# A change to a kernel

A Trainium2 kernel in raw Bass. Each change is traced through the code before it is run; then its result is given, and at the end why.

## The inputs

From the reference program:

~~~python
D_MODEL = 1024
BATCH = 1
SEQ = 256
DEPTH = 2
EPS = 1e-6
CHUNK = 128
RET_HEADS = 4
RET_DK = 256
RET_DV = 512
RET_QK = RET_HEADS * RET_DK
RET_V = RET_HEADS * RET_DV
ROPE_BASE = 10000.0
SSD_INNER = 2 * D_MODEL
SSD_HEADDIM = 64
SSD_HEADS = SSD_INNER // SSD_HEADDIM
SSD_GROUPS = 4
SSD_HPG = SSD_HEADS // SSD_GROUPS
SSD_STATE = 128
SSD_CONV = 4
SSD_BC = SSD_GROUPS * SSD_STATE
SSD_CONV_CH = SSD_INNER + 2 * SSD_BC
D_FF = -(-8 * D_MODEL // (3 * 256)) * 256
IN_SIZES = (RET_QK, RET_QK, RET_V, RET_V, SSD_INNER, SSD_CONV_CH, SSD_HEADS, D_MODEL, D_MODEL)
D_IN = sum(IN_SIZES)
GRID_W = 64
CTX_LEN = 256
N_HEADS = 8
Q_LORA = 256
KV_LORA = 128
QK_NOPE = 64
QK_ROPE = 32
V_HEAD = 64
ATT_WIDTH = N_HEADS * V_HEAD
ATT_SCALE = (QK_NOPE + QK_ROPE) ** -0.5
Q_BLOCK = 128
FOURIER_WIDTH = 256
POOL_WINDOWS = (2, 4, 8, 16)
POOL_GROUP = 64
POOL_WIDTH = POOL_GROUP * len(POOL_WINDOWS)
N_BRANCH = 3
PEER_HEADS = 8
N_KEYS = 128
N_EXPERTS = N_KEYS * N_KEYS
def setup_inputs(seed=0):
    out = dict(first_inputs(seed))
    for name, value in second_inputs(seed + 1).items():
        if name != "x":
            out[name + "_2"] = value
    return out
def setup_inputs(seed=0):
    import zlib
    import numpy as np
    out = dict(_drawn_inputs(seed))
    spreads = {}
    factors = {'d_skip': 4.579,
     'ssd_norm_w': 3.056,
     'ctx_2': 3.904,
     'b_mod_2': 3.782,
     'norm1_g_2': 6.611,
     'norm2_g_2': 35.968,
     'b_gate_2': 8.0,
     'q_norm_g_2': 8.0,
     'kv_norm_g_2': 8.0,
     'pool_scale_2': 8.0,
     'final_g_2': 8.335}
    for name, (base, spread) in spreads.items():
        noise = np.random.default_rng([zlib.crc32(name.encode()), seed]).standard_normal(out[name].shape)
        drawn = base * np.exp(spread * noise) if base else spread * noise
        out[name] = __import__('jax').numpy.asarray(drawn.astype(out[name].dtype))
    for name, factor in factors.items():
        out[name] = (out[name] * factor).astype(out[name].dtype)
    return out
~~~

## The kernel

This version passes the check below. Parts that the changes do not touch are left out, as marked.

~~~python
from contextlib import ExitStack
from itertools import chain, cycle
import concourse.bass as bass
from concourse import mybir
import numpy as np
P = 128
EPS = 1e-6
F32 = mybir.dt.float32
U32 = mybir.dt.uint32
ALU = mybir.AluOpType
ACT = mybir.ActivationFunctionType
AX = mybir.AxisListType
# ... lines 13 to 22 left out
def by2(ap):
    return ap.rearrange("p (a n) -> p a n", a=2)
class Arena:
    def __init__(self, base, start, size):
        self.base, self.start, self.size, self.at = base, start, size, 0
    def get(self, n, shape=None, parts=P):
        assert self.at + n <= self.size, (self.at, n, self.size)
        o = self.start + self.at
        self.at += n
        ap = self.base[0:parts, o:o + n]
        if shape is not None and len(shape) == 2:
            ap = ap.rearrange("p (a b) -> p a b", a=shape[0])
        elif shape is not None and len(shape) == 3:
            ap = ap.rearrange("p (a b c) -> p a b c", a=shape[0], b=shape[1])
        return ap
# ... lines 38 to 43 left out
        self.slot, self.ap, self.before = slot, slot.ap, slot.freed
# ... lines 45 to 48 left out
    def free(self, token):
        self.slot.freed = token
class Ring:
    def __init__(self, slots):
        self.slots, self.at = slots, 0
    def take(self):
        s = self.slots[self.at % len(self.slots)]
        self.at += 1
        return Turn(s)
# ... lines 58 to 60 left out
class Use:
    def __init__(self, bank, full=True):
        self.ap = bank.ap
        self.before = (bank.free_sem, bank.frees) if bank.frees else None
        bank.frees += 1
        self.free = (bank.free_sem, bank.frees)
        if full:
            bank.fulls += 1
            self.full = (bank.full_sem, bank.fulls)
class Banks:
    def __init__(self, banks):
        self.banks, self.at = banks, 0
    def take(self, full=True):
        b = self.banks[self.at % len(self.banks)]
        self.at += 1
        return Use(b, full)
class Rstd:
    def __init__(self, sm, n, at, mul, add, before, ss, var, done):
        self.sm, self.n, self.at, self.mul, self.add = sm, n, at, mul, add
        self.before, self.ss, self.var, self.done = before, ss, var, done
PACES = (0.8, 1.8, 1.5, 0.85, 0.46, 0.76)
A_SIZE = 27648
BIG_N = 53208
SIDE = 8300
class Plan:
    def __init__(self, nc, t, out, ctx):
        self.nc, self.t, self.out, self.ctx = nc, t, out, ctx
        self.items, self.sems, self.counts = [], {}, {}
        self.mods = nc.dram_tensor("mods", [2, 2, 6, 1024], F32, kind="Internal").ap()
        self.big = ctx.enter_context(nc.sbuf_tensor("big", [P, BIG_N], F32))
# ... lines 91 to 99 left out
        self.rows = whole.get(192, (2, 96))
        self.mcols = whole.get(192, (4, 48))
        self.gcols = whole.get(64, (8, 8))
        self.X = whole.get(2048, (2, 1024))
# ... lines 104 to 127 left out
    def tick(self, name, by=1):
        self.counts[name] = self.counts.get(name, 0) + by
        return (self.sem(name), self.counts[name])
    def put(self, kind, **args):
        self.items.append((kind, args))
    def load(self, ring, src, n):
        w = ring.take()
        w.dst, w.src = w.ap[:, 0:n], src
        return w
    def rstd_of(self, sm, at, mul, add):
        key = "a" if sm is self.small else "b"
        r = Rstd(sm, 1, at, mul, add, self.stat_end.get(key), self.tick("squares_done"), self.tick("var_done"),
                 self.tick("rstd_done"))
        self.stat_end[key] = r.var
        return r
    def rstd(self, sm, n, mul, add, apart=False):
        key = "a" if sm is self.small else "b"
        before, rs = self.stat_end.get(key), []
        for at in range(n if apart else 1):
# ... lines 147 to 150 left out
    def order(self):
        t = self.t
        rings = [Banks(self.bank[i:i + 2]) for i in (0, 2, 4, 6)]
        self.pa, self.py, self.pa2, self.pb = rings
        self.px, self.ps = Banks(self.bank[0:6]), Banks(self.bank[6:8])
        self.put("consts")
        ar = Arena(self.big, self.A0, BIG_N - self.A0)
        self.wx = [Slot(ar.get(2048), self.sem(f"wx{i}")) for i in range(5)]
# ... lines 159 to 188 left out
                yield step
    def x_stream(self, ar):
        yield from self.first_block()
        yield "alone"
# ... lines 193 to 198 stand in the diff
                                   [side.get(2048) for _ in range(3 if l else 4)], side if l else None)
    def context_stream(self):
        ar = Arena(self.big, self.B0, BIG_N - self.B0)
        few = [Slot(ar.get(2048), self.sem(f"wb{i}")) for i in range(2)]
        mark = ar.at
        yield from self.modulation(self.pb, few, ar)
        ar.at = mark
# ... lines 206 to 210 left out
    def context_keys(self):
        ar = Arena(self.big, BIG_N - SIDE, SIDE)
        hT = ar.get(2048, (8, 256))
        mark = ar.at
        h = ar.get(2048, (2, 1024))
        hT_ok = yield from self.modulate(self.ps, self.smallb, self.C, 1, 1, 0, h, hT, self.side_ok)
        ar.at = mark
        self.ctx_kv_ok = yield from self.apart_keys_values(self.ps, Ring(self.wx), self.smallb, ar, 1, hT, hT_ok,
                                                           self.KC, self.VC)
    def first_block(self):
        put, tick, t = self.put, self.tick, self.t
        sm, X = self.small, self.X
        ar = Arena(self.big, self.A0, A_SIZE)
        hT = ar.get(2048, (8, 256))
        wr = Ring([Slot(ar.get(2048), self.sem(f"wa{i}")) for i in range(3)])
        mem = [ar.get(2048) for _ in range(2)]
        tok1, tok2 = [Ring([Slot(by2(m[:, 1024 * i:1024 * i + 1024])) for i in range(2)]) for m in mem]
        wt = [Slot(m, self.sem(f"wt{i}")) for i, m in enumerate(mem)]
        area = ar.get(6144, (24, 256))
        qk, YT = area[:, 16:24, :], area[:, 0:16, :]
        MT = ar.get(2048, (8, 256))
# ... lines 232 to 240 left out
        early, late = [m.rearrange("p a b -> p (a b)")[:, 0:2048].rearrange("p (t d) -> p t d", t=2) for m in (area, MT)]
        self.x_ok = self.x_ok0 = tick("d_x", 16)
        def stats(tt, hn):
            r = self.rstd_of(sm, tt, 1.0 / 1024, EPS)
            put("row_stats", src=X[:, tt, :], dump=hn[:, tt, :], r=r, ready=self.x_ok if tt else self.x_ok0)
            return r
        def scaled(tt, hn, r):
            done = tick("rows_scaled")
            put("row_scale", src=X[:, tt, :], dst=hn[:, tt, :], by=sm[:, 8 + tt:9 + tt], r=r, done=done)
            return done
# ... lines 251 to 258 left out
        for tt in range(2):
            hT_ok = turn(tt, early, None if tt else rs[0], hs[tt], self.col[0, "nmix"])
            yield 1.5
        for l in range(2):
# ... lines 263 to 272 left out
            def begin(kind, w, u, ready=None):
                put(kind, ws=[w], w=w, u=u, hT=hT, ready=ready)
# ... lines 275 to 531 left out
            def mix_out(tt, b):
                u, two = wide.take(), ws[2 * b:2 * b + 2]
                put("mix_out", ws=[] if tt else two, two=two, u=u, MT=MT, tt=tt, ready=None if tt + b else self.mt_ok,
                    X=X[:, tt, 512 * b:512 * b + 512])
# ... lines 536 to 604 left out
        self.x_ok0 = full_rows(0, r0)
        self.first_r = stats(0, late)
        put("ffn_add", us=us[2:4], X=X[:, 1, :])
        self.x_ok = us[3].free
        self.x_ok = full_rows(1, stats(1, late))
        yield 10
    def modulation(self, banks, few, ar):
        put, tick, t = self.put, self.tick, self.t
        c2, c3 = ar.get(16), ar.get(16)
        bm = Ring([Slot(ar.get(512), self.sem(f"d_bm{i}")) for i in range(2)])
        wr = Ring([Slot(ap, self.sem(f"wm{i}")) for i, ap in enumerate([w.ap for w in few] + [ar.get(2048) for _ in range(5)])])
# ... lines 616 to 662 left out
        self.c_ok, self.b_free = u.free, [u.free]
        put("mods_stored", ready=self.mods_ok)
    def mix_phase(self, banks, wr, sm, ar, l, X, vec, rope_on):
        hT = ar.get(2048, (8, 256))
# ... lines 667 to 671 left out
        mark = ar.at
        h = ar.get(2048, (2, 1024))
        hT_ok = yield from self.modulate(banks, sm, X, l, vec, 0, h, hT)
        ar.at = mark
        yield from self.mixer(banks, wr, sm, ar, l, hT, hT_ok, X, vec, rope_on, cs)
    c_ok = first_r = None
    def modulate(self, banks, sm, X, l, vec, which, h, hT, room=None):
        put, tick = self.put, self.tick
        r0, self.first_r = (None, self.first_r) if vec else (self.first_r, None)
        rs = [r0 or self.rstd_of(sm, 0, 1.0 / 1024, EPS), self.rstd_of(sm, 1, 1.0 / 1024, EPS)]
        ready = self.c_ok if vec else self.x_ok
        for tt in range(1 if r0 else 0, 2):
            put("row_stats", src=X[:, tt, :], dump=h[:, tt, :], r=rs[tt], ready=ready, room=room)
        yield 3
        done = [tick("rows_scaled"), tick("rows_scaled_v")]
# ... lines 687 to 689 left out
        gain, shift = self.gcols[:, 4 * l + 2 * vec + which // 3, :], self.mcols[:, 2 * l + vec, 8 * which:8 * which + 8]
        for tt in range(2):
# ... lines 692 to 702 left out
        put, tick, t = self.put, self.tick, self.t
        gb, sc, sh = memory
# ... lines 705 to 709 left out
        full = (self.sem(lane), self.counts[lane])
        def rows(turned):
            put("mod_gain", gb=gb, sc=sc, loaded=full)
            yield 1.3
            for tt in range(2):
                done = tick("mod_rows")
                put("mod_row", h=h[:, tt, :], gain=sc, sh=sh, ready=turned, done=done)
                yield 2.5
            return done
# ... lines 719 to 722 left out
        args = dict(wt=wt, hT=hT, ready=ready, n=n, u=u, tmp=tmp, r=r, scaled=[self.tick("lowrank_rows"), u.free])
# ... lines 724 to 730 left out
        parts = [banks.take() for _ in range(2)]
        args = dict(n=n, tmp=tmp, dst=dst, gcols=gcols, parts=parts, scaled=scaled)
# ... lines 733 to 735 left out
        put, tick, t = self.put, self.tick, self.t
# ... lines 737 to 765 left out
        put, tick, t = self.put, self.tick, self.t
# ... lines 767 to 786 left out
        for at in range(0, 6, 2):
# ... lines 788 to 797 left out
    def mixer(self, banks, wr, sm, ar, l, hT, hT_ok, X, vec, rope_on, cs):
        put, tick, t = self.put, self.tick, self.t
# ... lines 800 to 804 left out
        early = rope_on
# ... lines 806 to 815 left out
        mark = ar.at
# ... lines 817 to 850 left out
        Q = ar.get(2048, (8, 256), parts=96)
# ... lines 852 to 860 left out
        got = {}
# ... lines 862 to 870 left out
        turned = low["parts"][1].free
# ... lines 872 to 916 left out
        if wide:
            yield from self.beside(fill, 11, attend(), 18)
        else:
            yield from attend()
        if not wide or l == 0:
            ar.at = mark
        if not wide:
            if not early:
# ... lines 925 to 933 stand in the diff
            for b in range(3):
                if wide:
                    sgs.append(got["gate", c, b])
                else:
                    sgs.append(gate(b, c, Turn(sg_slots[b])))
# ... lines 939 to 943 left out
            mixed = tick("mixed")
            put("mix", ws=[w], us=us, srcs=((attT, 0, 4), (fT, 4, 2), (pyT, 6, 2)), sgs=sgs, ty=ty,
                MT=MT[:, 2 * c:2 * c + 2, :], done=mixed, ready=[got["aT"], got["f_ok"], got["py_ok"]] if c == 0 else [])
# ... lines 947 to 952 stand in the diff
            done = tick("token_mixed")
# ... lines 954 to 963 stand in the diff
        ar = kept or ar
        SC1 = ar.get(2048, (8, 256))
        rk = dict(cand=ar.get(256, (16, 16)), oh=ar.get(512, (32, 16)), sv=ar.get(32, (2, 16)), si=ar.get(32, (2, 16)),
                  sf=ar.get(32, (2, 16)), tp=ar.get(16).bitcast(U32), ab=ar.get(32, (2, 16)), ia=ar.get(32, (2, 16)),
                  iot=iot, iot_ok=iot_ok, l=l)
        ix_ok, gates_ok, ended = [[None] * 8 for _ in range(2)], {}, {}
        def rank(tt, h, sc, sc_ok, held=None):
            for p in range(2):
                put("rank_keys", src=sc[:, p, :], vals=rk["sv"][:, p, :], idx=rk["si"].bitcast(U32)[:, p, :],
                    ready=sc_ok if p == 0 else None)
                yield 1.8
            put("rank_pairs", tv=tvs[tt][:, h, :], rk=rk)
            yield 2.6
            ix_ok[tt][h] = tick("index_done")
            put("rank_index", rk=rk, dst=[e[:, tt, 16 * h:16 * h + 16] for e in eix], done=ix_ok[tt][h])
            if held:
                held.free(ix_ok[tt][h])
            yield 4.2
        def gates(tt, g):
# ... lines 983 to 990 left out
        scores = []
        asked = []
        def query(i, w=None):
            ws = [] if w else [self.load(wr, t["wpq"][l, i], 2048)]
            w, u, qt = w or ws[0], b2.take(), qts.take()
            w.free(u.full)
            put("peer_q", ws=ws, w=w, u=u, hT=hT, ready=hT_ok if i == 0 else None)
            asked.append((u, qt))
            ended["hT"] = u.full
        def score(i):
            u, qt = asked[i]
            v, sc = b2.take(), SC0.take()
            qt.free(v.full)
# ... lines 1004 to 1018 stand in the diff
            first = ranks(tiles=(0,))
            for i in range(9):
                if i < 8:
                    query(i)
                    yield 7
                    score(i)
# ... lines 1025 to 1031 stand in the diff
        h2 = ar.get(2048, (2, 1024))
        act, gat = ar.get(256, (2, 128)), ar.get(256, (2, 128))
        eix = [ar.get(256, (2, 128)).bitcast(U32) for _ in range(indices)]
        iot = ar.get(16)
        gl = ar.get(128 if vec else 32)
        iot_ok = tick("d_iota_c" if vec else "d_iota_x", 16)
        put("load_iota_c" if vec else "load_iota", dst=iot, done=iot_ok, before=[ready])
        mark = ar.at
        hT = ar.get(2048, (8, 256))
        keys = ar.get(2048, (16, 128))
        keys_ok = tick("d_keys_c" if vec else "d_keys_x", 16)
        put("load_keys_c" if vec else "load_keys", dst=keys, src=t["keys"][l], done=keys_ok, before=[ready])
        hT_ok = yield from self.modulate(banks, sm, X, l, vec, 3, h2, hT)
        return ar, mark, h2, act, gat, eix, gl, hT, hT_ok, keys, dict(keys=keys, keys_ok=keys_ok, iot=iot, iot_ok=iot_ok)
    def peer_c(self, banks, wr, sm, start, size, gslots, l, X):
        put, tick, t = self.put, self.tick, self.t
        got = yield from self.peer_queries(banks, sm, start, size, l, X, 1, self.c_ok, 2)
        ar, mark, h2, act, gat, eix, gl, hT, hT_ok, keys, rest = got
        m3 = ar.at
        kept = Arena(self.big, start + size - 3248, 3248)
        rows = self.modulated_rows(l, 1, 3, "norm2", h2, [ar.get(1024) for _ in range(3)], self.b_free)
        rows_ok = yield from rows(hT_ok)
        ar.at = m3
# ... lines 1055 to 1061 stand in the diff
        m5, m5_ok = wr.slots[wr.at % 2], tick("d_m5_c", 16)
        put("load_row", dst=m5.ap[:, 0:1024], src=self.mods[l, 1, 5:6, :].to_broadcast([P, 1024]), done=m5_ok, before=[m5.freed])
        assert ar.at <= size - 3248
        ar.at = mark
        free = []
# ... lines 1067 to 1070 left out
        second = ranks(tiles=(1,))
# ... lines 1072 to 1076 left out
        for n, (kind, tt, k) in enumerate(steps):
# ... lines 1078 to 1106 left out
            yield 1.5
        end = tick("peer_added")
        put("peer_add", m5=m5.ap[:, 0:1024], loaded=m5_ok, acc=h2, X=X, done=end)
        self.c_ok, self.b_free = end, [end]
# ... lines 1111 to 1147 stand in the diff
            put("load_row", dst=fw, src=t["fnorm"][1].to_broadcast([P, 1024]), done=fw_ok, before=[self.x_ok])
        by_pe = [[Use(banks.banks[2 * tt + i]) for i in range(2)] for tt in range(2)]
        pairs, free = [], []
        def more(ap, freed=None):
            s = Slot(ap, self.sem(f"pair{len(pairs)}"))
            s.count, s.freed = self.pair_counts.get(len(pairs), 0), freed
            pairs.append(s)
# ... lines 1155 to 1162 stand in the diff
            more(w.ap, w.freed)
            lent.append((w, pairs[-1]))
        lend(self.wx[3])
        lend(self.wx[4])
        for ap in places[-2:]:
            more(ap, rows_ok)
# ... lines 1169 to 1186 left out
        def rows_up(tt, rows, args):
            ok = tick("act_done")
# ... lines 1189 to 1212 left out
        at = 0
        for n, (tt, k) in enumerate(steps):
# ... lines 1215 to 1257 left out
def group(pe, o, pairs):
    n = len(pairs)
    for i, (a, b) in enumerate(pairs):
        last = pe.matmul(o, a, b, start=(i == 0), stop=(i == n - 1))
    return last
def tokens_first(pe, u, wt, hT, n=256, tiles=(0, 1)):
    o = by2(u.ap[:, 0:2 * n])
    for tt in tiles:
        last = group(pe, o[:, tt, :], [(hT[:, k, tt * P:tt * P + P], wt[:, k, 0:n]) for k in range(hT.shape[1])])
    return last
def channels_first(pe, u, wt, hT, blocks=(0, 1)):
    o = by2(u.ap)
    for i in blocks:
        last = group(pe, o[:, i, :], [(wt[:, k, i * P:i * P + P], hT[:, k, :]) for k in range(hT.shape[1])])
    return last
def turned(u, n):
    return u.ap[:, 0:n * P].rearrange("p (n t) -> p n t", n=n)
def tensor_program(pe, p):
    ident, umask, ones = p.ident, p.umask, p.ones
    def opened(u):
        if u.before:
            pe.wait_ge(*u.before)
    def k8(w):
        return w.dst.rearrange("p (k n) -> p k n", k=8)
# ... lines 1282 to 1290 left out
        for _ in range(n):
            pe.matmul(u.ap[:, 0:256], ident, p.masks, start=True, stop=True)
    def row_turn(src, us, ready, r=None, **_):
# ... lines 1294 to 1306 left out
        tokens_first(pe, u, k8(ws[0]), hT, n=32).then_inc(u.full[0], 1)
# ... lines 1308 to 1333 left out
        tokens_first(pe, u, k8(w), hT, tiles=(0,))
    def tokens_ended(w, u, hT):
        tokens_first(pe, u, k8(w), hT, tiles=(1,)).then_inc(u.full[0], 1)
# ... lines 1337 to 1342 left out
        for tt, u in enumerate(us):
# ... lines 1344 to 1355 left out
        for h, d, ok, y in ys:
# ... lines 1357 to 1397 left out
        wk = w.dst.rearrange("p (k n) -> p k n", k=16)
        opened(u)
        for ok in ready:
# ... lines 1401 to 1405 left out
        wk = w.dst.rearrange("p (k n) -> p k n", k=16)
        for ok in ready:
# ... lines 1408 to 1425 left out
        wk = by2(w.dst)
# ... lines 1427 to 1440 left out
        for i, (w, done) in enumerate(zip(three, dones)):
# ... lines 1442 to 1469 left out
    def col_turn(h, us, done, r=None, **_):
# ... lines 1471 to 1481 left out
        for ok in ready or ():
            pe.wait_ge(*ok)
        pe.wait_ge(*ws[0].full)
        tokens_first(pe, u, wt, hT, n=n).then_inc(u.full[0], 1)
    def low_turn(n, tmp, parts, scaled, **_):
        for tt, v in enumerate(parts):
# ... lines 1488 to 1509 left out
        for tt, u in enumerate(vu):
# ... lines 1511 to 1525 left out
    def att_score(q, pairs, h, u, ready, **_):
        opened(u)
        for ok in ready:
            pe.wait_ge(*ok)
# ... lines 1530 to 1545 left out
    def fourier(ws, u, ua, uf, hT, zfT, AB, **_):
# ... lines 1547 to 1551 left out
        for tt, v in enumerate(ua):
            opened(v)
            group(pe, v.ap, [(zfT[:, k, tt * P:tt * P + P], FC[:, k, :]) for k in range(2)]).then_inc(v.full[0], 1)
# ... lines 1555 to 1580 left out
    def token_gate(ws, u, hT, **_):
        channel_chunk(u, ws[0], hT)
    def mix(ws, us, srcs, ready, **_):
        wk = k8(ws[0])
        for ok in ready:
            pe.wait_ge(*ok)
        pe.wait_ge(*ws[0].full)
        for u, (src, k0, n) in zip(us, srcs):
            o = by2(u.ap)
            opened(u)
            for m in range(2):
                last = group(pe, o[:, m, :], [(wk[:, k0 + k, m * P:m * P + P], src[:, k, :]) for k in range(n)])
            last.then_inc(u.full[0], 1)
    def token_out(ws, u, MT, ready, **_):
# ... lines 1595 to 1600 stand in the diff
        channel_chunk(u, w, hT)
    def peer_scores(u, qt, keys, i, ready, keys_ok, **_):
        o = by2(u.ap)
        opened(u)
        if keys_ok:
            pe.wait_ge(*keys_ok)
        pe.wait_ge(*ready)
        for tt in range(2):
# ... lines 1609 to 1612 left out
    def up_pe(row, full, d, diag, us, k, done, **_):
# ... lines 1614 to 1623 left out
    kinds = dict(consts=consts, row_turn=row_turn, dt=dt, dt_sums=dt_sums, channels_begun=channels_begun,
                 tokens_begun=tokens_begun, branch_begun=branch_begun, conv_in=conv_in, gate_in=gate_in,
                 xs_turn=xs_turn, group_mask=group_mask, heads=heads, heads_end=heads_end, group_turn=group_turn,
                 v_in=v_in, rope_in=rope_in, scores=scores, score_v=score_v, head_turn=group_turn,
                 branch_gate=branch_gate, branch_out=branch_out, mix_out=mix_out, ffn_in=ffn_in, ffn_begun=ffn_begun, ffn_second=ffn_second,
# ... lines 1629 to 1635 stand in the diff
def vector_program(v, p):
    step_sem = p.sem("vector_step")
    steps = [0]
    def step(inst):
# ... lines 1640 to 1664 left out
    def row_stats(r, **_):
# ... lines 1666 to 1726 left out
        v.scalar_tensor_tensor(conv["dst"], h, 1.0, c, ALU.add, ALU.mult).then_inc(conv["done"][0], 1)
# ... lines 1728 to 1732 left out
        v.scalar_tensor_tensor(gate["dst"], gate["h"].ap, 1.0, by2(u.ap), ALU.add, ALU.mult).then_inc(u.free[0], 1)
# ... lines 1734 to 1755 left out
        for tt in range(2):
# ... lines 1757 to 1790 left out
        for tt, u in enumerate(yp):
# ... lines 1792 to 1842 left out
        for ok in ready:
# ... lines 1844 to 1855 left out
        src = turned(u, 4).rearrange("p b (j r) -> p r j b", j=4)[:, 0:2]
# ... lines 1857 to 1868 left out
    def row_scale_v(src, dst, by, r, done):
        v.wait_ge(*r.done)
        v.tensor_scalar(dst, src, by, None, ALU.mult).then_inc(done[0], 1)
    def col_turn_out(us, dst, gain, shift, cols_ok, **_):
        u = us[1]
        v.wait_ge(*cols_ok)
# ... lines 1875 to 1880 left out
    def low_turn_out(n, dst, gcols, parts, **_):
        for tt, u in enumerate(parts):
            v.wait_ge(*u.full)
            v.tensor_tensor(dst[:, :, tt * P:tt * P + P], turned(u, n // P), bc(gcols, P), ALU.mult).then_inc(u.free[0], 1)
# ... lines 1885 to 1900 left out
        for tt, u in enumerate(vu):
            v.wait_ge(*u.full)
            v.tensor_copy(Vv[:, tt, :], u.ap).then_inc(u.free[0], 1)
    def q_up(Q, u2, cs, rt, done, **_):
# ... lines 1905 to 1908 left out
    def load_cs(done, **_):
        v.wait_ge(*done)
    def att_score(nk, u, sm, c, rc, peak, before, **_):
# ... lines 1912 to 1919 left out
    def fourier(ua, AB, **_):
        for tt, u in enumerate(ua):
# ... lines 1922 to 1928 left out
    def mix(us, sgs, ty, MT, done, **_):
        for b, (u, (s, s_ok)) in enumerate(zip(us, sgs)):
# ... lines 1931 to 1933 left out
            v.scalar_tensor_tensor(ty if b else MT, s.ap, 1.0, by2(u.ap), ALU.add, ALU.mult).then_inc(u.free[0], 1)
# ... lines 1935 to 1937 left out
            if b == 2:
                v.tensor_tensor(MT, MT, ty, ALU.add).then_inc(done[0], 1)
                v.wait_ge(*done)
    def token_out(u, ty, m2, m2_ok, X, done, **_):
        if m2_ok:
            v.wait_ge(*m2_ok)
        v.wait_ge(*u.full)
        v.scalar_tensor_tensor(ty, by2(u.ap), 0.5, bcm(m2, 2), ALU.mult, ALU.mult).then_inc(u.free[0], 1)
# ... lines 1946 to 1951 stand in the diff
        step(v.max_index(idx[:, 0:8], vals[:, 0:8], src))
        settled()
        step(v.match_replace(src, vals[:, 0:8], src, -3.0e38))
# ... lines 1955 to 1969 left out
    def rank_index(rk, dst, done):
        ab, ia, oh, sf, iot = rk["ab"], rk["ia"], rk["oh"], rk["sf"], rk["iot"]
# ... lines 1972 to 1979 left out
        v.wait_ge(*rk["iot_ok"])
# ... lines 1981 to 2001 left out
    def gates(g3, tv, low, **_):
# ... lines 2003 to 2015 left out
    def gelu(at, u, ag, gat, cubed, **_):
# ... lines 2017 to 2034 left out
    def gelu_all_end(at, u, gat, tanh, done):
# ... lines 2036 to 2038 left out
        v.tensor_tensor(at, u, gat, ALU.mult).then_inc(done[0], 1)
# ... lines 2040 to 2044 left out
    def up(s, by, at, first, ready, chain, done):
        v.wait_ge(*ready)
        v.wait_ge(*s.full)
        if first:
            v.wait_ge(p.sem("rows_read"), rows_read[0])
            v.tensor_scalar(at, s.ap, by, None, ALU.mult).then_inc(done[0], 1)
        else:
            v.wait_ge(*chain)
            v.scalar_tensor_tensor(at, s.ap, by, at, ALU.mult, ALU.add).then_inc(done[0], 1)
# ... lines 2054 to 2076 left out
    def final(X, by, fw, r, loaded, normed, **_):
        v.wait_ge(*loaded)
        v.wait_ge(*r.done)
        v.scalar_tensor_tensor(X, X, by, fw, ALU.mult, ALU.mult).then_inc(normed[0], 1)
    kinds = dict(consts=consts, block_consts=block_consts, row_stats=row_stats, row_turn=row_turn, dt=dt, dt_sums=dt_sums,
                 conv_in=conv_in, conv_end=conv_end, gate_in=gate_in, group_mask=group_mask, heads=heads, group_gate=group_gate, group_stats=group_stats,
                 group_turn=group_turn, rope_in=rope_in, scores=scores, score_v=score_v, head_gate=head_gate,
# ... lines 2084 to 2090 stand in the diff
    for kind, args in p.items:
        if kind in kinds:
            kinds[kind](**args)
def scalar_program(s, p):
# ... lines 2095 to 2105 left out
    def row_stats(src, dump, r, ready, room=None):
        for ok in (ready, room):
            if ok:
                s.wait_ge(*ok)
        squares(r, [src], [dump])
    def row_scale(src, dst, by, r, done, ready=None):
# ... lines 2112 to 2115 left out
        s.activation(dst, src, ACT.Copy, scale=by).then_inc(done[0], 1)
# ... lines 2117 to 2141 left out
    def xs_turn(us, dst, before, **_):
        if before:
            s.wait_ge(*before)
        for u, d in zip(us, dst):
            s.wait_ge(*u.full)
            s.copy(d, turned(u, 2)).then_inc(u.free[0], 1)
# ... lines 2148 to 2181 left out
    def branch_gate(u, s=None, **_):
# ... lines 2183 to 2186 left out
        e.activation(sc.ap, by2(u.ap), ACT.Tanh, scale=0.5).then_inc(u.free[0], 1)
# ... lines 2188 to 2197 left out
    def col_turn_out(us, dst, gain, shift, cols_ok, **_):
        u = us[0]
        s.wait_ge(*cols_ok)
# ... lines 2201 to 2207 left out
    def low_rank_scale(n, u, tmp, r, scaled, **_):
# ... lines 2209 to 2211 left out
        for tt in range(2):
            s.activation(tmp[:, tt, :], o[:, tt, :], ACT.Copy, scale=r.sm[:, 8 + tt:9 + tt]).then_inc(scaled[tt][0], 1)
    def key_rope_out(u, K, **_):
        s.wait_ge(*u.full)
        s.copy(K[64:96, :, :], bcm(u.ap[64:96, 0:256], 8)).then_inc(u.free[0], 1)
    def key_roped(K, rt, turned, done, **_):
        s.wait_ge(*turned)
        s.copy(K[64:96, :, :], bcm(rt[64:96, 0, :], 8)).then_inc(done[0], 1)
    def kv_up(K, ku, at, **_):
        for j, u in enumerate(ku, at):
            s.wait_ge(*u.full)
            s.copy(K[0:64, 2 * j:2 * j + 2, :], by2(u.ap[0:64, :])).then_inc(u.free[0], 1)
    def q_up(Q, u, **_):
        s.wait_ge(*u.full)
        s.copy(Q, by2(u.ap[0:96, :])).then_inc(u.free[0], 1)
# ... lines 2227 to 2230 left out
    def att_turn(dst, u, **_):
        s.wait_ge(*u.full)
        s.copy(dst, turned(u, 4)).then_inc(u.free[0], 1)
    def att_turnp(nk, u, pt, **_):
# ... lines 2235 to 2237 left out
        s.copy(pt.ap[:, 0:nk, :], turned(u, nk)).then_inc(u.free[0], 1)
    def att_score(nk, u, p, sm, c, peak, **_):
# ... lines 2240 to 2244 left out
    def fourier(u, uf, zfT, fT, **_):
        s.wait_ge(*u.full)
        s.copy(zfT, by2(u.ap)).then_inc(u.free[0], 1)
        s.wait_ge(*uf.full)
        s.copy(fT, by2(uf.ap)).then_inc(uf.free[0], 1)
    def pool(u, zp, **_):
        s.wait_ge(*u.full)
        s.copy(zp, by2(u.ap)).then_inc(u.free[0], 1)
    def token_gate(u, bias, s=None, **_):
        sc = s
        if sc.before:
            e.wait_ge(*sc.before)
        e.wait_ge(*u.full)
        for m in range(2):
            last = e.activation(sc.ap[:, m, :], by2(u.ap)[:, m, :], ACT.Tanh, scale=0.5, bias=bias[m])
        last.then_inc(u.free[0], 1)
    def peer_q_out(u, qt, **_):
        if qt.before:
# ... lines 2263 to 2268 stand in the diff
        s.wait_ge(*u.full)
        s.copy(sc.ap.rearrange("p a b -> p (a b)"), u.ap[:, 0:256])
        s.copy(SC1[:, i, :], u.ap[:, 256:512]).then_inc(u.free[0], 1)
    def gates(g3, low, exp, **_):
        s.wait_ge(*low)
        s.activation(g3, g3, ACT.Exp).then_inc(exp[0], 1)
    def gelu(u, cubed, tanh, **_):
# ... lines 2276 to 2280 left out
    def up_pe(d, by, ready, diag, **_):
# ... lines 2282 to 2284 left out
        s.activation(d.ap, p.ident, ACT.Copy, scale=by).then_inc(diag[0], 1)
    e = s
    kinds = dict(consts=consts, row_stats=row_stats, row_scale=row_scale, dt=dt, conv_in=conv_in, conv_end=conv_end, gate_in=gate_in,
                 xs_turn=xs_turn, heads=heads, group_stats=group_stats, v_in=v_in, score_v=score_v, head_turn=head_turn,
# ... lines 2289 to 2295 stand in the diff
            kinds[kind](**args)
def gpsimd_program(g, p):
    def consts():
# ... lines 2299 to 2314 left out
    def mod_load(gb, sc, sh, srcs, loaded, before):
        for ok in before:
            g.wait_ge(*ok)
        for dst, src in zip((gb, sh, sc), srcs):
            g.dma_start(dst, src).then_inc(loaded[0], 16)
    def load_iota(dst, done, before):
        g.wait_ge(*before[0])
        g.dma_start(dst, p.t["iota16"]).then_inc(done[0], 16)
    def load_keys(dst, src, done, before):
# ... lines 2324 to 2331 left out
def sync_program(q, p):
# ... lines 2333 to 2355 left out
    def mods_stored(ready):
        for ok in ready:
            q.wait_ge(*ok)
    def mod_load(gb, sc, sh, srcs, loaded, before):
        for ok in before:
            q.wait_ge(*ok)
# ... lines 2362 to 2442 left out
def chunks(w, n=256):
    L, K, N = w.shape
# ... lines 2445 to 2524 left out
~~~

## The check

Each version is built for the chip and then run in the instruction-level simulator with its race detector on. The run must end, and the outputs must be finite and agree with the reference within bounds. A version can fail by a data race, a semaphore race, a deadlock, NaN or inf, wrong values, a read of memory that it has not written, or a refusal by the build. The simulator fills memory that was never written with NaN and refuses most reads of bytes that still belong to an earlier tile.

## Change 1, to the kernel above

~~~diff
--- before.py
+++ after.py
@@ -193,6 +193,7 @@
         for l in range(2):
             ar.at = self.xmark
             yield from self.mix_phase(self.px, Ring(self.wx), self.small, ar, l, self.X, 0, True)
+            self.wx = self.wx[4:] + self.wx[:4]
             side = Arena(self.big, BIG_N - SIDE, SIDE)
             yield from self.peer_x(self.px, self.small, self.A0 + self.xmark, BIG_N - self.A0 - self.xmark - SIDE, l,
                                    self.X, iter(()) if l else self.context_keys(),
@@ -925,9 +926,11 @@
                 zfT, AB, fT, zp, poT, pyT = mixed_buffers()
                 yield from spectral()
             sg_slots = [Slot(ar.get(512, (2, 256))) for _ in range(3)]
-        ty = ar.get(512, (2, 256))
-        MT = ar.get(2048, (8, 256))
-        m2 = ar.get(1024)
+        room = ar
+        if not vec:
+            room = Arena(self.big, BIG_N - SIDE, SIDE)
+            room.at = 4096
+        MT, m2, ty = room.get(2048, (8, 256)), room.get(1024), room.get(512, (2, 256))
         mixed = None
         for c in range(4):
             sgs = []
@@ -947,6 +950,10 @@
             yield
         m2_ok = tick("d_m2_c" if vec else "d_m2_x", 16)
         put("load_row", dst=m2, src=self.mods[l, vec, 2:3, :].to_broadcast([P, 1024]), done=m2_ok, before=[got["aT"]])
+        if not vec:
+            assert wr.at % 5 == 0 and wr.slots == self.wx, wr.at
+            self.mixed, self.tile_out = mixed, self.tiles_out(banks, wr, l, X, MT, m2, m2_ok, ty, mixed)
+            return
         for i in range(4):
             w, u = self.load(wr, t["wout"][l, i], 2048), banks.take()
             w.free(u.full)
@@ -954,10 +961,24 @@
             put("token_out", ws=[w], u=u, MT=MT, ready=None if i else mixed, ty=ty, m2=m2[:, 256 * i:256 * i + 256],
                 m2_ok=None if i else m2_ok, X=X[:, :, 256 * i:256 * i + 256], done=done)
             yield
-        if vec:
-            self.c_ok, self.b_free = done, [done]
-        else:
-            self.x_ok = done
+        self.c_ok, self.b_free = done, [done]
+    def tiles_out(self, banks, wr, l, X, MT, m2, m2_ok, ty, mixed):
+        put = self.put
+        ws = [self.load(wr, self.t["wout"][l, i], 2048) for i in range(4)]
+        def begin(tt, b):
+            u = Use(banks.banks[2 * tt + b])
+            two = ws[2 * b:2 * b + 2]
+            put("tile_begun", ws=[] if tt else two, w=two[0], u=u, MT=MT, tt=tt, ready=None if tt + b else mixed)
+            def end():
+                done = self.tick("token_mixed")
+                put("tile_out", w=two[1], u=u, MT=MT, tt=tt, ty=ty.rearrange("p a b -> p (a b)"), m2=m2[:, 512 * b:512 * b + 512],
+                    m2_ok=None if tt + b else m2_ok, X=X[:, tt, 512 * b:512 * b + 512], done=done)
+                if tt:
+                    for w in two:
+                        w.free(u.full)
+                return done
+            return end
+        return begin
     def routing(self, ar, b2, wr, sm, l, vec, hT, hT_ok, keys, keys_ok, iot, iot_ok, tvs, gat, eix, qts, GH, kept=None):
         put, tick, t = self.put, self.tick, self.t
         SC0 = Ring([Slot(ar.get(256, (2, 128))) for _ in range(3 if GH == 8 else 8)])
@@ -1004,15 +1025,34 @@
             put("peer_q_out", u=u, qt=qt)
             put("peer_scores", u=v, qt=qt, keys=keys, i=i, ready=u.free, keys_ok=keys_ok if i == 0 else None)
             put("peer_scores_out", u=v, i=i, sc=sc, SC1=SC1)
-            scores.append((sc, v.free))
+            scores.append((sc, [v.free, v.free]))
             ended["keys"] = v.full
+        def query_tile(tt, w, keys_ok):
+            u, qt = b2.take(), qts.take()
+            if not tt:
+                asked.append(None)
+            put("peer_q_tile", w=w, u=u, hT=hT[:, :, tt * P:tt * P + P], ready=hT_ok[tt])
+            if tt:
+                w.free(u.full)
+            def score_tile():
+                v, sc = b2.take(), scores[0][0] if tt else SC0.take()
+                qt.free(v.full)
+                put("peer_q_tile_out", u=u, qt=qt)
+                put("peer_scores_tile", u=v, qt=qt, keys=keys, ready=u.free, keys_ok=None if tt else keys_ok)
+                put("peer_scores_tile_out", u=v, before=None if tt else sc.before,
+                    dst=SC1[:, 0, :] if tt else sc.ap.rearrange("p a b -> p (a b)"))
+                if tt:
+                    scores[0][1].append(v.free)
+                else:
+                    scores.append((sc, [v.free]))
+            return score_tile
         def ranks(asking=None, tiles=(0, 1)):
             for tt in tiles:
                 for h in range(8):
                     while asking and len(scores) <= h:
                         next(asking)
                     sc, ok = scores[h]
-                    yield from rank(tt, h, by2(SC1[:, h, :]) if tt else sc.ap, ok, None if tt else sc)
+                    yield from rank(tt, h, by2(SC1[:, h, :]) if tt else sc.ap, ok[tt], None if tt else sc)
                     if (h + 1) % GH == 0:
                         yield from gates(tt, h // GH)
         def route():
@@ -1025,7 +1065,7 @@
                 for _ in range(4 if i else 0):
                     yield next(first)
             yield from first
-        return route, query, score, ranks, ix_ok, gates_ok, ended
+        return route, query, score, ranks, ix_ok, gates_ok, ended, query_tile
     def peer_queries(self, banks, sm, start, size, l, X, vec, ready, indices):
         put, tick, t = self.put, self.tick, self.t
         ar = Arena(self.big, start, size)
@@ -1055,7 +1095,7 @@
         qts = Ring([Slot(ar.get(512, (2, 256)))])
         qts.slots[0].freed = rows_ok
         tvs = [kept.get(128, (8, 16)) for _ in range(2)]
-        route, _, _, ranks, ix_ok, gates_ok, _ = self.routing(ar, banks, wr, sm, l, 1, hT, hT_ok, tvs=tvs, gat=gat, eix=eix,
+        route, _, _, ranks, ix_ok, gates_ok, _, _ = self.routing(ar, banks, wr, sm, l, 1, hT, hT_ok, tvs=tvs, gat=gat, eix=eix,
                                                               qts=qts, GH=8, kept=kept, **rest)
         yield from route()
         yield "pace", PACES[3]
@@ -1111,37 +1151,84 @@
     def peer_x(self, banks, sm, start, size, l, X, side, spare, last):
         put, tick, t = self.put, self.tick, self.t
         wr = Ring(self.wx[:3])
-        early = [self.load(wr, t["wpq"][l, i], 2048) for i in range(3)]
+        early = [self.load(wr, t["wpq"][l, 0], 2048)]
         put("prefetch", ws=early)
-        got = yield from self.peer_queries(banks, sm, start, size, l, X, 0, self.x_ok, 1)
-        ar, mark, h2, act, gat, eix, gl, hT, hT_ok, keys, rest = got
-        eix = eix[0]
+        ar = Arena(self.big, start, size)
+        h2 = ar.get(2048, (2, 1024))
+        act, gat, eix = ar.get(256, (2, 128)), ar.get(256, (2, 128)), ar.get(256, (2, 128)).bitcast(U32)
+        iot, gl = ar.get(16), ar.get(32)
+        hT = ar.get(2048, (8, 256))
+        keys = ar.get(2048, (16, 128))
+        iot_ok, keys_ok = tick("d_iota_x", 16), tick("d_keys_x", 16)
+        put("load_keys", dst=keys, src=t["keys"][l], done=keys_ok, before=[self.mixed])
+        put("load_iota", dst=iot, done=iot_ok, before=[self.mixed])
         ag = ar.get(32)
         both = ar.get(1024)
         qts = Ring([Slot(both[:, 512 * i:512 * i + 512].rearrange("p (a n) -> p a n", a=2)) for i in range(2)])
         tvs = [ar.get(128, (8, 16)) for _ in range(2)]
-        parts = self.routing(ar, Banks(banks.banks[4:6]), wr, sm, l, 0, hT, hT_ok, tvs=tvs, gat=gat, eix=[eix], qts=qts, GH=1, **rest)
-        _, query, score, ranks, ix_ok, gates_ok, ended = parts
+        hT_ok = []
+        parts = self.routing(ar, Banks(banks.banks[4:6]), wr, sm, l, 0, hT, hT_ok, keys=keys, keys_ok=None, iot=iot, iot_ok=iot_ok,
+                             tvs=tvs, gat=gat, eix=[eix], qts=qts, GH=1)
+        _, query, score, ranks, ix_ok, gates_ok, ended, query_tile = parts
         yield "alone"
         dgs = Ring([Slot(ar.get(128)) for _ in range(5)])
         places = [ar.get(2048) for _ in range((ar.size - ar.at) // 2048)]
+        gain, shift = self.gcols[:, 4 * l + 1, :], self.mcols[:, 2 * l, 24:32]
+        def stats(tt, ready):
+            r = self.rstd_of(sm, tt, 1.0 / 1024, EPS)
+            put("row_stats", src=X[:, tt, :], dump=h2[:, tt, :], r=r, ready=ready)
+            return r
+        def scaled(tt, r, ready):
+            done = tick("rows_scaled")
+            put("row_scale", src=X[:, tt, :], dst=h2[:, tt, :], by=sm[:, 8 + tt:9 + tt], r=r, done=done, ready=ready)
+            us = [Use(banks.banks[i]) for i in range(2)]
+            return dict(h=h2[:, tt, :], us=us, dst=hT[:, :, tt * P:(tt + 1) * P], done=done, gain=gain, shift=shift,
+                        cols_ok=self.cols_ok)
+        def turned(args):
+            put("col_turn_out", **args)
+            hT_ok.append([u.free for u in args["us"]])
+        begin = self.tile_out
+        begin(0, 0)()
+        x_ok0 = begin(0, 1)()
+        r0 = stats(0, x_ok0)
+        begin(1, 0)()
+        first = scaled(0, r0, x_ok0)
+        put("col_turn", **first)
+        turned(first)
+        end = begin(1, 1)
+        score_tile = query_tile(0, early[0], keys_ok)
+        self.x_ok = end()
+        score_tile()
+        early += [self.load(wr, t["wpq"][l, i], 2048) for i in (1, 2)]
+        put("prefetch", ws=early[1:])
         rows = self.modulated_rows(l, 0, 3, "norm2", h2, [places[-2][:, 0:1024], places[-2][:, 1024:2048], places[-1][:, 0:1024]],
                                    [self.x_ok])
         def ask():
-            for i in range(8):
+            score_tile = query_tile(1, early[0], None)
+            yield
+            score_tile()
+            yield
+            for i in range(1, 8):
                 query(i, early[i] if i < 3 else None)
                 yield
                 score(i)
                 yield
         asking = ask()
         route = ranks(asking)
-        for _ in range(3):
+        next(route)
+        second = scaled(1, stats(1, self.x_ok), self.x_ok)
+        next(route)
+        put("col_turn", **second)
+        next(route)
+        turned(second)
+        next(route)
+        for _ in range(2):
             next(asking)
-        for _ in range(6):
+        for _ in range(2):
             next(route)
-        for _ in range(7):
+        for _ in range(8):
             next(asking)
-        rows_ok = yield from rows(hT_ok)
+        rows_ok = yield from rows(hT_ok[0] + hT_ok[1])
         m5, m5_ok = both, tick("d_m5_x", 16)
         if last:
             fw, fw_ok, dump = last.get(1024), tick("d_final", 16), last.get(1024)
@@ -1155,8 +1242,8 @@
             free.append(s)
         for ap in places[:-2]:
             more(ap)
-        for ap in spare:
-            more(ap)
+        for i, ap in enumerate(spare):
+            more(ap, self.x_ok if i > 1 else None)
         brief = [] if last else pairs[-len(spare):]
         lent = []
         def lend(w):
@@ -1595,6 +1682,34 @@
         if ready:
             pe.wait_ge(*ready)
         token_chunk(u, ws[0], MT)
+    def tile_begun(w, u, MT, tt, ready, **_):
+        opened(u)
+        if ready:
+            pe.wait_ge(*ready)
+        pe.wait_ge(*w.full)
+        wk = k8(w)
+        group(pe, u.ap[:, 0:256], [(MT[:, k, tt * P:tt * P + P], wk[:, k, :]) for k in range(8)])
+    def tile_out(w, u, MT, tt, **_):
+        pe.wait_ge(*w.full)
+        wk = k8(w)
+        group(pe, u.ap[:, 256:512], [(MT[:, k, tt * P:tt * P + P], wk[:, k, :]) for k in range(8)]).then_inc(u.full[0], 1)
+    def peer_q_tile(w, u, hT, ready):
+        opened(u)
+        for ok in ready:
+            pe.wait_ge(*ok)
+        pe.wait_ge(*w.full)
+        wk = k8(w)
+        for i in range(2):
+            last = group(pe, u.ap[:, i * P:i * P + P], [(wk[:, k, i * P:i * P + P], hT[:, k, :]) for k in range(8)])
+        last.then_inc(u.full[0], 1)
+    def peer_scores_tile(u, qt, keys, ready, keys_ok):
+        opened(u)
+        if keys_ok:
+            pe.wait_ge(*keys_ok)
+        pe.wait_ge(*ready)
+        for m in range(2):
+            last = pe.matmul(u.ap[:, m * P:m * P + P], qt.ap[:, m, 0:P], keys[:, m, :], start=True, stop=True)
+        last.then_inc(u.full[0], 1)
     def peer_q(w, u, hT, ready, **_):
         for ok in ready or ():
             pe.wait_ge(*ok)
@@ -1629,7 +1744,8 @@
                  ffn_out=ffn_out, ffn_last=ffn_last, mod=mod,
                  mod_columns=mod_columns, col_turn=col_turn, low_rank=low_rank, low_turn=low_turn, key_rope=key_rope, key_roped=key_roped,
                  kv_up=kv_up, kv_up_made=kv_up, q_up=q_up, att_score=att_score, att_turnp=att_turnp, att_out=att_out, att_turn=att_turn, fourier=fourier, pool=pool,
-                 token_gate=token_gate, mix=mix, token_out=token_out, peer_q=peer_q, peer_scores=peer_scores, up_pe=up_pe)
+                 token_gate=token_gate, mix=mix, token_out=token_out, tile_begun=tile_begun, tile_out=tile_out, peer_q=peer_q,
+                 peer_q_tile=peer_q_tile, peer_scores=peer_scores, peer_scores_tile=peer_scores_tile, up_pe=up_pe)
     for kind, args in p.items:
         if kind in kinds:
             kinds[kind](**args)
@@ -1946,6 +2062,14 @@
         v.wait_ge(*u.free)
         v.tensor_tensor(X, X, ty, ALU.add).then_inc(done[0], 1)
         v.wait_ge(*done)
+    def tile_out(u, ty, m2, m2_ok, X, done, **_):
+        if m2_ok:
+            v.wait_ge(*m2_ok)
+        v.wait_ge(*u.full)
+        v.scalar_tensor_tensor(ty, u.ap, 0.5, m2, ALU.mult, ALU.mult).then_inc(u.free[0], 1)
+        v.wait_ge(*u.free)
+        v.tensor_tensor(X, X, ty, ALU.add).then_inc(done[0], 1)
+        v.wait_ge(*done)
     def best(src, vals, idx):
         step(v.max(vals[:, 0:8], src))
         settled()
@@ -2084,7 +2208,7 @@
                  branch_out=branch_out, mix_out=mix_out, ffn_in=ffn_in, ffn_add=ffn_add, full_norm=full_norm, mod_c=mod_c,
                  context_in=context_in, mod_add=mod_add, mod_gain=mod_gain, mod_row=mod_row, mod_zero=mod_zero,
                  mod_columns=mod_columns, row_scale_v=row_scale_v, col_turn_out=col_turn_out, low_rank_mid=low_rank_mid, low_turn_out=low_turn_out, key_roped=key_roped, kv_up=kv_up, kv_up_out=kv_up,
-                 q_up=q_up, load_cs=load_cs, att_score=att_score, fourier=fourier, pool=pool, mix=mix, token_out=token_out,
+                 q_up=q_up, load_cs=load_cs, att_score=att_score, fourier=fourier, pool=pool, mix=mix, token_out=token_out, tile_out=tile_out,
                  rank_keys=rank_keys, rank_pairs=rank_pairs, rank_index=rank_index, gates=gates, gates_end=gates_end,
                  gelu=gelu, gelu_end=gelu_end, gelu_all=gelu_all, gelu_all_end=gelu_all_end, down=down, up=up,
                  peer_part=peer_part, peer_add=peer_add, final=final)
@@ -2263,6 +2387,16 @@
             s.wait_ge(*qt.before)
         s.wait_ge(*u.full)
         s.copy(qt.ap, by2(u.ap) if len(qt.ap.shape) == 3 else u.ap).then_inc(u.free[0], 1)
+    def peer_q_tile_out(u, qt):
+        if qt.before:
+            s.wait_ge(*qt.before)
+        s.wait_ge(*u.full)
+        s.copy(qt.ap[:, :, 0:P], by2(u.ap[:, 0:256])).then_inc(u.free[0], 1)
+    def peer_scores_tile_out(u, before, dst):
+        if before:
+            s.wait_ge(*before)
+        s.wait_ge(*u.full)
+        s.copy(dst, u.ap[:, 0:256]).then_inc(u.free[0], 1)
     def peer_scores_out(u, i, sc, SC1, **_):
         if sc.before:
             s.wait_ge(*sc.before)
@@ -2289,7 +2423,8 @@
                  branch_gate=branch_gate, ffn_in=ffn_in, mod_c=mod_c, context_in=context_in, col_turn_out=col_turn_out,
                  low_rank_out=low_rank_out, low_rank_scale=low_rank_scale, key_rope_out=key_rope_out, key_roped=key_roped, kv_up=kv_up, kv_up_out=kv_up, q_up=q_up,
                  att_out=att_out, att_turn=att_turn, att_turnp=att_turnp, att_score=att_score, fourier=fourier, pool=pool,
-                 token_gate=token_gate, peer_q_out=peer_q_out, peer_scores_out=peer_scores_out, gates=gates, gelu=gelu,
+                 token_gate=token_gate, peer_q_out=peer_q_out, peer_scores_out=peer_scores_out, peer_q_tile_out=peer_q_tile_out,
+                 peer_scores_tile_out=peer_scores_tile_out, gates=gates, gelu=gelu,
                  gelu_all=gelu_all, up_pe=up_pe)
     for kind, args in p.items:
         if kind in kinds:
~~~

### Trace

1. Hunks in order.
- `x_stream`: rotates `self.wx` by one after each x mix.
- Mixer allocation: for x, MT, m2 and ty move to the side arena at 4096. For context they stay in `ar`, in a new order.
- Mixer end: x no longer emits `token_out`. It keeps `self.mixed` and a `tiles_out` closure with an assert on the ring position.
- `tiles_out`: wout as four (tt, b) tiles, in banks 2tt+b.
- `routing`: score tokens become lists, and `query_tile` is added.
- `peer_c`: unpacks one more value.
- `peer_x`: own allocation, interleaved tiles, new `ask` order, and `spare[2:]` guarded by `x_ok`.
- Tensor, vector and scalar programs: handlers and table entries.

2. Weight slots. Call the mix ring s0..s4. The assert demands `wr.at % 5 == 0`, so the four wout loads take s0..s3. The last mix load took s4. After rotation `self.wx = [s4, s0, s1, s2, s3]`, and `Ring(self.wx[:3])` gives s4, s0, s1. `early[0]` goes to s4, whose earlier use is a mix load. Could s0 be overwritten while tile (1,0) reads it? `early[1:]` is loaded after `self.x_ok = end()`, and by then `if tt: for w in two: w.free(u.full)` has run for b=0 (s0, s1) and b=1 (s2, s3). `lend(self.wx[3])` and `lend(self.wx[4])` are s2 and s3, also freed. At l=1 the mix makes a fresh `Ring(self.wx)`, so the assert compares equal lists. Whether `wr.at` is a multiple of 5 depends on loads left out.

3. The loads themselves. `put("tile_begun", ws=[] if tt else two, ...)` hands s0, s1 at (0,0) and s2, s3 at (0,1), each once. `tile_begun` waits `two[0].full` and `tile_out` waits `two[1].full`. The tt=1 tiles reuse the same turns. No load is missing or doubled.

4. Side arena: MT 4096..6144, m2 6144..7168, ty 7168..7680, below 8300. Spare slots are 0, 2048, 4096 and 6144 for l=0. For l=1 there are three, then fw 6144..7168 and dump 7168..8192. Does a gather into 4096 or 6144 meet tile reads of MT? `more(ap, self.x_ok if i > 1 else None)` waits for the last tile addition, which follows all PE reads of MT. fw waits `before=[self.x_ok]`. Slots 0 and 1 do not touch MT. `context_keys` uses the same area with `room=self.side_ok` on its first writes, but the line that sets `side_ok` is left out.

5. Who held side+4096 before the x mix? At l=1 the l=0 spare gathers did. The peer sum precedes X of layer 1, and m2's load waits `got["aT"]`, which descends from that X. At l=0 the context stream's arena runs from B0 to BIG_N, covering the side. `first_block` is followed by `yield "alone"`, but its driver is left out. If the context stream were still running beside the l=0 mix, MT would race with it. The name and the x arena, which spans A0 to BIG_N, suggest the context work is finished, yet no printed line proves it. Whether the mixer's own `ar` buffers reach the side also depends on left-out sizes. This stays an open risk.

6. Early reuse of mixer memory. `load_keys` and `load_iota` wait only `self.mixed`, no longer `x_ok`. The last `mixed` is incremented by the DVE after all three branch `u.full` waits and gate reads, so attT, fT, pyT, hT and the gates are dead. The only data still live, MT, m2 and ty, moved to the side. Closed by `v.tensor_tensor(MT, MT, ty, ALU.add).then_inc(done[0], 1)`.

7. Tile results. `tile_begun` fills columns 0:256 and `tile_out` 256:512 of one bank. The second group's start clears the bank's written-bits, but the Trainium skill's PSUM page says bits are cleared, not data, and the first group is complete. The increment is on the last matmul, and the TensorE page has matmuls completing in program order. For b the weights are wout blocks 2b and 2b+1, matching X columns 512b..512b+511 and the same m2 slice. ty is 512 wide and its reuse is closed by `v.wait_ge(*done)`.

8. Tokens. With N the earlier `token_mixed` count, the tiles give N+1, N+2, N+3, N+4 in DVE order. `x_ok0` is N+2, so the tt=0 statistics read complete rows while the DVE writes only X[:,1,:]. `self.x_ok` is N+4 and `stats(1, self.x_ok)` waits it. The tick for (1,1) comes in `end()`, in item order.

9. Banks. Tiles take 0, 1, 2. `scaled(0)` takes 0, 1 again, with `before` set to the tile frees. Tile (1,1) takes 3 and `scaled(1)` takes 0, 1. Queries take 4, scores 5, alternating. Tile (1,1) is half filled while `peer_q_tile` writes bank 4, so no bank is shared. Each use has one free: `tile_out` on DVE, `col_turn_out` us[1] on DVE and us[0] on ScalarE, and the copies on ScalarE.

10. Deadlock trial.
- PE: tiles 00, 01, 10, col_turn, begun 11, peer_q_tile, out 11, peer_scores_tile.
- DVE: out 00, 01, row_stats, out 10, col_turn_out, out 11, rank.
- ScalarE: row_stats, row_scale, col_turn_out, q copy, score copy, row_stats 1.

`peer_q_tile` waits `hT_ok[0]`, whose DVE part needs only out 10 and col_turn, both earlier on PE. It never needs out 11. No cycle. The sync loads wait only on earlier PE work.

11. Generators. The first `next(route)` needs `len(scores) > 0`, and `score_tile()` for tt=0 has appended one entry. Four route steps give keys, keys, pairs, index. `turned(second)` precedes the fourth, so `hT_ok[1]` exists when `ask` first calls `query_tile(1, ...)`. `asked` holds None at 0 and `query(1)` lands at 1, which `score(1)` reads. Last trip: `ask` still yields 2+14=16 times, with 10 direct calls as before. `ok[1]` for head 0 was appended by the second ask step, long before tile 1 is ranked.

12. Query memory. `early[0]` stays held through both tiles and is freed at tt=1. `query(3)` reloads that slot later. qts slots 0 and 1 serve the two tiles, and `query(1)` gets slot 0 with `before = v.full`. tt=1 writes `SC1[:, 0, :]`, while sc of tt=0 is being changed by the ranks in another buffer. PE waits `keys_ok` at the tt=0 score, ordering its later reads too. DVE waits `rk["iot_ok"]` in `rank_index`.

13. Shapes. `peer_q_tile` puts channels i·128 by 128 tokens at columns i·128, and the copy `by2(u.ap[:, 0:256])` is [P,2,128] like `qt.ap[:, :, 0:P]`. Keys m = 0, 1 fit head 0. ScalarE and DVE PSUM accesses are fp32 and each takes one PSUM input.

14. Scaled rows. Squares dump to h2, then `row_scale` overwrites after `r.done`, which descends from the squares. Gain index 4l+1 and shift 24:32 equal `modulate`'s expression at vec 0, which 3. `mod_row` waits `hT_ok[0] + hT_ok[1]`, so PE has read h2 first. `self.cols_ok` is set on lines left out.

15. Weighing. Slots, banks, tokens and generators close. The riskiest new access is the MT write into the side arena in the l=0 mix. Later users are closed by `more(ap, self.x_ok if i > 1 else None)`, while earlier ones rest on the "alone" driver. A data race there is the main alternative. The forecast is a pass.

Verdict before the run: it passes the check (chance of passing: 76 in 100).

### Result

The version deadlocked.

~~~text
DeadlockException: Deadlock detected!
simulate(): machine quiescent with 44 timeline(s) still parked — deadlock:
  core 0 I-14918: parked on SemWait { wait: SyncWait { sync_type: semaphore, id: 100, ant_name: Some("full0"), wait_mode: sem_ge_imm, wait_value: Some(96), wait_reg: None }, receive_overhead_ns: 7 }
  core 0 I-21369: parked on SemWait { wait: SyncWait { sync_type: semaphore, id: 169, ant_name: Some("token_mixed"), wait_mode: sem_ge_imm, wait_value: Some(6), wait_reg: None }, receive_overhead_ns: 4 }
  core 0 I-25931: parked on SemWait { wait: SyncWait { sync_type: semaphore, id: 143, ant_name: Some("var_done"), wait_mode: sem_ge_imm, wait_value: Some(37), wait_reg: None }, receive_overhead_ns: 35 }
  core 0 I-28631: parked on SemWait { wait: SyncWait { sync_type: semaphore, id: 104, ant_name: Some("full2"), wait_mode: sem_ge_imm, wait_value: Some(49), wait_reg: None }, receive_overhead_ns: 0 }
  core 0 I-6749: parked on SemWait { wait: SyncWait { sync_type: semaphore, id: 116, ant_name: Some("wx0"), wait_mode: sem_ge_imm, wait_value: Some(96), wait_reg: None }, receive_overhead_ns: 29 }
[cut]
~~~

## Trying a fix

Step 2 takes early[1:] as issued after the tiles, but `put("prefetch", ws=early)` stores the list itself. The later `early +=` extends that object in place, so the first prefetch also carries the reloads of s0 and s1. The tt=1 tile at b=0 is on bank 2, and `w.free(u.full)` makes its full token their `before`. This is likely the `full2` 49 wait, on the load queue; the loader is left out. `wx0` 96 is the sixth load of s0, for tile (0,0), queued behind it. PE waits for that load, so bank 0's `full0` 96 likely never arrives, nor `token_mixed` 6, which is `x_ok0` after four context ticks. `var_done` 37 likely follows from the missing statistics. The message is cut after five of 44 waits. The stored list must keep one load. Rebinding `early` at the extension does that and also ends the doubled issue by the second prefetch. No other printed list handed to `put` is extended later and still used.

~~~diff
--- before.py
+++ after.py
@@ -1200,5 +1200,5 @@
         self.x_ok = end()
         score_tile()
-        early += [self.load(wr, t["wpq"][l, i], 2048) for i in (1, 2)]
+        early = early + [self.load(wr, t["wpq"][l, i], 2048) for i in (1, 2)]
         put("prefetch", ws=early[1:])
         rows = self.modulated_rows(l, 0, 3, "norm2", h2, [places[-2][:, 0:1024], places[-2][:, 1024:2048], places[-1][:, 0:1024]],
~~~

The first prefetch now holds only the s4 load, whose release comes from the mix. The four wout loads follow, and the s0 and s1 reloads come after every tile item, once each. `ask` is defined after the rebinding, so it sees all three turns. No space, bank or count changes. The remaining risk is a fault the deadlock hid, mainly a race in the side arena or with left-out users of the rotated slots. A pass is the likelier outcome. Chance of passing: 77 in 100.

The patched version passed the check.

The run confirms that rebinding `early` ends the deadlock and that no hidden fault failed the check; the patched version was not run on a chip. The patch cures the fault and gives up none of the change. The forecast's "after every tile item" is true of the wout tiles but not of every tile item: the tt=1 `peer_q_tile` is put after the second prefetch. Which queue parked on which count was a guess at left-out lines.

## Why change 1 failed

The deciding rule comes from the code: `put` stores a reference, and the programs are emitted after the plan is complete, so an item holds what its list contains at the end. A load queue takes its items in order, so a load that waits for a later tile also holds back the wout loads that this tile needs. The loader's lines are left out, so that one queue issues both is inferred from the parked waits and from the one-line patch that passed.

Before the change `early` got its three loads before the `put` and was never extended. A chip would hang too: the Trainium skill's DMA page puts semaphore waits on the issuing sequencer before dispatch.

The trace in hindsight. Step 10 went wrong: "The sync loads wait only on earlier PE work." It assumed that each `prefetch` item holds the list as it was at the `put`. Step 3 made the same assumption in "No load is missing or doubled", having looked only at wout. Step 2 placed the loads by where `early +=` runs, not by which items refer to the list.

`self.items.append((kind, args))` does not copy the lists in `args`, and the printed programs loop over `p.items` afterwards. Together with the in-place `early +=`, that showed the three-element item before the run.

Step 9's banks and step 11's counts hold (16 yields, 10 direct calls, 6 direct route steps). The open risk of step 5, MT in the side arena, stands unchanged in the patched version and did not fail there.

To carry over. When a plan stores arguments and emits them later, check whether any list given to `put` is afterwards changed in place, by `+=`, `append` or an assignment to an element. If it is, replay every program that reads the item with the final contents, including each load's `before` wait.
